# Depthwise-convolution row loading one block ahead in half-width tiles, with reordered matmuls in the solve and chain and smaller scratch in the RWKV groups

A Trainium2 kernel in Tile, reviewed for correctness before it was run.

## The reference

~~~python
import jax, jax.numpy as jnp
from jax import lax
import numpy as np
D_MODEL = 1024
BATCH = 1
SEQ = 512
DEPTH = 1
CHUNK = 64
CONV_WIDTH = 31
CONV_DIM = D_MODEL
RWKV_DIM = D_MODEL
RWKV_HEAD = 64
RWKV_HEADS = RWKV_DIM // RWKV_HEAD
DECAY_LORA = 64
AAA_LORA = 64
GATE_LORA = 128
D_FF = 4 * D_MODEL
N_BRANCH = 2
RMS_EPS = 1e-6
LN_EPS = 1e-5
GN_EPS = 64e-5
RWKV_COLS = 3 * RWKV_DIM + DECAY_LORA + AAA_LORA + GATE_LORA
IN_COLS = 2 * CONV_DIM + RWKV_COLS + N_BRANCH * D_MODEL
kernel_name = 'hybrid_conformer_rwkv7_adaln_block'
def rms_norm(x, gain):
    xf = x.astype(jnp.float32)
    y = xf * lax.rsqrt(jnp.mean(xf * xf, axis=-1, keepdims=True) + RMS_EPS)
    return (y * gain.astype(jnp.float32)).astype(x.dtype)
def layer_norm(x, gain, bias):
    xf = x.astype(jnp.float32)
    mu = jnp.mean(xf, axis=-1, keepdims=True)
    var = jnp.mean(jnp.square(xf - mu), axis=-1, keepdims=True)
    y = (xf - mu) * lax.rsqrt(var + LN_EPS)
    return (y * gain.astype(jnp.float32) + bias.astype(jnp.float32)).astype(x.dtype)
def modulate(h, shift, scale):
    return h * (1.0 + scale[:, None, :]) + shift[:, None, :]
def conformer_conv(u, conv_w, conv_b, ln_g, ln_b, w_pw, b_pw):
    za, zb = jnp.split(u, 2, axis=-1)
    z = za * jax.nn.sigmoid(zb)
    z = lax.conv_general_dilated(
        z, conv_w[:, None, :].astype(z.dtype), window_strides=(1,),
        padding=[(CONV_WIDTH - 1, 0)],
        dimension_numbers=('NWC', 'WIO', 'NWC'),
        feature_group_count=CONV_DIM) + conv_b
    z = jax.nn.silu(layer_norm(z, ln_g, ln_b))
    return z @ w_pw + b_pw
def rwkv7_scan(r, w, k, v, a, b):
    bsz, _, h, n = r.shape
    def step(S, inp):
        r_t, w_t, k_t, v_t, a_t, b_t = inp
        Sa = jnp.einsum('bhij,bhj->bhi', S, a_t)
        S = S * w_t[:, :, None, :] + Sa[..., None] * b_t[:, :, None, :] + v_t[..., None] * k_t[:, :, None, :]
        y = jnp.einsum('bhij,bhj->bhi', S, r_t)
        return S, y
    xs = tuple(jnp.moveaxis(t, 1, 0) for t in (r, w, k, v, a, b))
    S0 = jnp.zeros((bsz, h, n, n), jnp.float32)
    _, ys = lax.scan(step, S0, xs)
    return jnp.moveaxis(ys, 0, 1)
def rwkv7_mix(u, mix, w0, w2, a0, a2, g2, k_k, k_a, r_k, gn_g, gn_b, w_o):
    bsz, t, _ = u.shape
    u_prev = jnp.pad(u, ((0, 0), (1, 0), (0, 0)))[:, :-1]
    u = u + mix * (u_prev - u)
    r, k, v, xw, xa, xg = jnp.split(
        u, [RWKV_DIM, 2 * RWKV_DIM, 3 * RWKV_DIM, 3 * RWKV_DIM + DECAY_LORA,
            3 * RWKV_DIM + DECAY_LORA + AAA_LORA], axis=-1)
    w_log = -jax.nn.softplus(-(w0 + jnp.tanh(xw) @ w2)) - 0.5
    decay = jnp.exp(-jnp.exp(w_log.astype(jnp.float32)))
    a = jax.nn.sigmoid(a0 + xa @ a2)
    g = jax.nn.sigmoid(xg) @ g2
    hs = (bsz, t, RWKV_HEADS, RWKV_HEAD)
    kk = (k * k_k).astype(jnp.float32).reshape(hs)
    kk = kk / jnp.maximum(jnp.linalg.norm(kk, axis=-1, keepdims=True), 1e-12)
    k = k * (1.0 + (a - 1.0) * k_a)
    r_h, k_h, v_h = r.reshape(hs), k.reshape(hs), v.reshape(hs)
    a_h = a.astype(jnp.float32).reshape(hs)
    y = rwkv7_scan(r_h.astype(jnp.float32), decay.reshape(hs), k_h.astype(jnp.float32),
                   v_h.astype(jnp.float32), -kk, kk * a_h)
    mu = jnp.mean(y, axis=-1, keepdims=True)
    var = jnp.mean(jnp.square(y - mu), axis=-1, keepdims=True)
    y = ((y - mu) * lax.rsqrt(var + GN_EPS)).reshape(bsz, t, RWKV_DIM)
    y = (y * gn_g.astype(jnp.float32) + gn_b.astype(jnp.float32)).astype(u.dtype)
    bonus = (jnp.sum(r_h * k_h * r_k, axis=-1, keepdims=True) * v_h).reshape(bsz, t, RWKV_DIM)
    return ((y + bonus) * g) @ w_o
def hybrid_layer(x, c, w_ada, b_ada, g_norm1, w_in, conv_w, conv_b, conv_ln_g, conv_ln_b,
                 w_conv_pw, b_conv_pw, rwkv_mix, rwkv_w0, rwkv_w2, rwkv_a0, rwkv_a2, rwkv_g2,
                 rwkv_k_k, rwkv_k_a, rwkv_r_k, rwkv_gn_g, rwkv_gn_b, w_rwkv_o, w_out,
                 g_norm2, w_ff1, w_ff2):
    mod = jax.nn.silu(c) @ w_ada + b_ada
    shift1, scale1, gate1, shift2, scale2, gate2 = jnp.split(mod, 6, axis=-1)
    h = modulate(rms_norm(x, g_norm1), shift1, scale1)
    u = h @ w_in
    u_conv, u_rwkv, u_gate = jnp.split(u, [2 * CONV_DIM, 2 * CONV_DIM + RWKV_COLS], axis=-1)
    y_conv = conformer_conv(u_conv, conv_w, conv_b, conv_ln_g, conv_ln_b, w_conv_pw, b_conv_pw)
    y_rwkv = rwkv7_mix(u_rwkv, rwkv_mix, rwkv_w0, rwkv_w2, rwkv_a0, rwkv_a2, rwkv_g2,
                       rwkv_k_k, rwkv_k_a, rwkv_r_k, rwkv_gn_g, rwkv_gn_b, w_rwkv_o)
    g_conv, g_rwkv = jnp.split(jax.nn.sigmoid(u_gate), N_BRANCH, axis=-1)
    merged = g_conv * y_conv + g_rwkv * y_rwkv
    x = x + gate1[:, None, :] * (merged @ w_out)
    h2 = modulate(rms_norm(x, g_norm2), shift2, scale2)
    ff = jnp.square(jax.nn.relu(h2 @ w_ff1)) @ w_ff2
    return x + gate2[:, None, :] * ff
def setup_inputs(seed: int = 0) -> dict:
    key = jax.random.key(seed)
    ks = iter(jax.random.split(key, 40))
    f32 = jnp.float32
    L, D = DEPTH, D_MODEL
    def nrm(shape, scale):
        return jax.random.normal(next(ks), shape, f32) * scale
    return {
        'x': nrm((BATCH, SEQ, D), 1.0),
        'c': nrm((BATCH, D), 1.0),
        'w_ada': nrm((L, D, 6 * D), 0.5 * D ** -0.5),
        'b_ada': nrm((L, 6 * D), 0.01),
        'g_norm1': 1.0 + nrm((L, D), 0.02),
        'w_in': nrm((L, D, IN_COLS), D ** -0.5),
        'conv_w': nrm((L, CONV_WIDTH, CONV_DIM), CONV_WIDTH ** -0.5),
        'conv_b': nrm((L, CONV_DIM), 0.01),
        'conv_ln_g': 1.0 + nrm((L, CONV_DIM), 0.02),
        'conv_ln_b': nrm((L, CONV_DIM), 0.01),
        'w_conv_pw': nrm((L, CONV_DIM, D), CONV_DIM ** -0.5),
        'b_conv_pw': nrm((L, D), 0.01),
        'rwkv_mix': jax.random.uniform(next(ks), (L, RWKV_COLS), f32),
        'rwkv_w0': jax.random.uniform(next(ks), (L, RWKV_DIM), f32, -6.0, 1.0),
        'rwkv_w2': nrm((L, DECAY_LORA, RWKV_DIM), 0.5 * DECAY_LORA ** -0.5),
        'rwkv_a0': nrm((L, RWKV_DIM), 0.5),
        'rwkv_a2': nrm((L, AAA_LORA, RWKV_DIM), AAA_LORA ** -0.5),
        'rwkv_g2': nrm((L, GATE_LORA, RWKV_DIM), GATE_LORA ** -0.5),
        'rwkv_k_k': 0.85 + nrm((L, RWKV_DIM), 0.05),
        'rwkv_k_a': 1.0 + nrm((L, RWKV_DIM), 0.05),
        'rwkv_r_k': nrm((L, RWKV_HEADS, RWKV_HEAD), 0.1),
        'rwkv_gn_g': 1.0 + nrm((L, RWKV_DIM), 0.02),
        'rwkv_gn_b': nrm((L, RWKV_DIM), 0.01),
        'w_rwkv_o': nrm((L, RWKV_DIM, D), RWKV_DIM ** -0.5),
        'w_out': nrm((L, D, D), D ** -0.5),
        'g_norm2': 1.0 + nrm((L, D), 0.02),
        'w_ff1': nrm((L, D, D_FF), D ** -0.5),
        'w_ff2': nrm((L, D_FF, D), D_FF ** -0.5),
        'g_final': 1.0 + nrm((D,), 0.02),
    }
def reference(x, c, w_ada, b_ada, g_norm1, w_in, conv_w, conv_b, conv_ln_g, conv_ln_b,
              w_conv_pw, b_conv_pw, rwkv_mix, rwkv_w0, rwkv_w2, rwkv_a0, rwkv_a2, rwkv_g2,
              rwkv_k_k, rwkv_k_a, rwkv_r_k, rwkv_gn_g, rwkv_gn_b, w_rwkv_o, w_out,
              g_norm2, w_ff1, w_ff2, g_final):
    for l in range(DEPTH):
        x = hybrid_layer(x, c, w_ada[l], b_ada[l], g_norm1[l], w_in[l], conv_w[l], conv_b[l],
                         conv_ln_g[l], conv_ln_b[l], w_conv_pw[l], b_conv_pw[l], rwkv_mix[l],
                         rwkv_w0[l], rwkv_w2[l], rwkv_a0[l], rwkv_a2[l], rwkv_g2[l], rwkv_k_k[l],
                         rwkv_k_a[l], rwkv_r_k[l], rwkv_gn_g[l], rwkv_gn_b[l], w_rwkv_o[l],
                         w_out[l], g_norm2[l], w_ff1[l], w_ff2[l])
    return rms_norm(x, g_final)
_first_inputs = setup_inputs
def setup_inputs(seed=0):
    import zlib
    import numpy as np
    out = dict(_first_inputs(seed))
    spreads = {}
    factors = {'b_ada': 3.737,
     'g_norm1': 8.0,
     'conv_b': 200.0,
     'conv_ln_g': 200.0,
     'conv_ln_b': 200.0,
     'b_conv_pw': 200.0,
     'rwkv_w2': 64.0,
     'rwkv_a0': 3.477,
     'rwkv_k_k': 200.0,
     'rwkv_k_a': 7.461,
     'rwkv_gn_g': 200.0,
     'rwkv_gn_b': 200.0,
     'g_norm2': 51.072,
     'g_final': 20.377,
     'conv_w': 7.179,
     'w_conv_pw': 6.041,
     'rwkv_w0': 8.0}
    for name, (base, spread) in spreads.items():
        noise = np.random.default_rng([zlib.crc32(name.encode()), seed]).standard_normal(out[name].shape)
        drawn = base * np.exp(spread * noise) if base else spread * noise
        out[name] = __import__('jax').numpy.asarray(drawn.astype(out[name].dtype))
    for name, factor in factors.items():
        out[name] = (out[name] * factor).astype(out[name].dtype)
    return out
_narrow_inputs = setup_inputs
def setup_inputs(seed=0):
    out = dict(_narrow_inputs(seed))
    wider = {'conv_ln_g': 3.76,
     'conv_ln_b': 7.1,
     'b_conv_pw': 12.0,
     'rwkv_k_k': 12.0,
     'rwkv_gn_g': 12.0,
     'rwkv_gn_b': 12.0,
     'g_final': 3.05}
    for name, times in wider.items():
        mean = out[name].mean()
        out[name] = (mean + times * (out[name] - mean)).astype(out[name].dtype)
    return out
_drawn_inputs = setup_inputs
def setup_inputs(seed=0):
    import zlib
    import numpy as np
    out = dict(_drawn_inputs(seed))
    spreads = {}
    factors = {'rwkv_gn_b': 3.303}
    for name, (base, spread) in spreads.items():
        noise = np.random.default_rng([zlib.crc32(name.encode()), seed]).standard_normal(out[name].shape)
        drawn = base * np.exp(spread * noise) if base else spread * noise
        out[name] = __import__('jax').numpy.asarray(drawn.astype(out[name].dtype))
    for name, factor in factors.items():
        out[name] = (out[name] * factor).astype(out[name].dtype)
    return out
~~~

## The kernel before

This version passed the check below.

Parts that the change does not touch are left out, as marked.

~~~python
from contextlib import ExitStack, contextmanager
import concourse.bass as bass
import concourse.tile as tile
from concourse import mybir
from concourse._compat import with_exitstack
F32 = mybir.dt.float32
F32R = mybir.dt.float32r
AF = mybir.ActivationFunctionType
ALU = mybir.AluOpType
AX = mybir.AxisListType
PSUM = bass.MemoryType.PSUM
P = 128
T = 512
D = 1024
KC = 8
C = 64
NCH = 8
TAPS = 31
TQ, TG = 4, 8
WINDOWS = ("tctcgg|g", "tctcgg|tg", "tcgc|tggg", "tggg|ggg")
FORWARD = {
    "k": (10, 10, 10, 10), "solve": (127, 153, 48, -153), "window": (0, 7, -47, -43), "chain": (-98, 348, 51, 37),
    "post": (64, 3, 0, 359), "between": (49, 49, 49, 49), "norm": (300,), "silu": (-100,), "amid": (500,),
}
PREP_AT = (0, 6)
SOLVE_AT = (1, 13, 13, 13)
NORM_AT, NORM_STEP = 63, 9
POST_AT = 5
EARLY = 2
PAD = TAPS
ZW = PAD + T
ZS = T + TQ * (TG - 1)
KAPPA = 0.6065306597126334
VEC = {}
_n = 0
for _name, _w in (
    ("c", 8), ("b_ada", 48), ("g_norm1", 8), ("conv_b", 8), ("ln_g", 8), ("ln_b", 8), ("b_pw", 8),
    ("mix", 26), ("w0", 8), ("a0", 8), ("k_k", 8), ("k_a", 8), ("r_k", 8), ("gn_g", 8), ("gn_b", 8),
    ("g_norm2", 8), ("g_final", 8), ("conv_w", 8 * TQ * TG),
):
    VEC[_name] = (_n, _w)
    _n += _w
NVEC = _n
CST = {}
_n = 0
for _name, _w in (("e4", 512), ("ident", 128), ("gmask", 128), ("blk32", 32), ("stk", 32), ("blk", 128)):
    CST[_name] = (_n, _w)
    _n += _w
NCST = _n
@with_exitstack
def tile_block(ctx: ExitStack, tc: tile.TileContext, xT, vec, cst, x0, w_ada, w_in, w2a2, g2w,
               w_pw, w_o, w_out, w_ff1, w_ff2, out):
    nc = tc.nc
    sb = ctx.enter_context(tc.tile_pool(name="sb", bufs=1))
    pools = {}
    ps = ctx.enter_context(tc.tile_pool(name="ps", bufs=1, space=PSUM))
    dve, act, pool, pe = nc.vector, nc.scalar, nc.gpsimd, nc.tensor
    cnt = [0]
    def nm(s):
        cnt[0] += 1
        return f"{s}{cnt[0]}"
    @contextmanager
    def forward(section, g=0, shift=True):
        off = FORWARD[section][g]
        if not off:
            yield
            return
        with tc.high_priority(offset=off):
            a = tc.cur_priority
            yield
            n = tc.cur_priority - a
        if shift:
            tc.cur_priority += n
    A2 = {"BK", "Pt", "s4", "X", "tm", "TT", "kk", "co", "w2t"}
    def t2k(shape=(P, T), dt=F32, tag="t2k", bufs=9):
        home = sb if tag == "t2k" else pools["A2" if tag in A2 else "A"]
        return home.tile(list(shape), dt, name=nm(tag), tag=tag, bufs=bufs)
    def b8(dt=F32, shape=(P, 4, T)):
        return sb.tile(list(shape), dt, name=nm("b8"), tag="b8", bufs=4)
    def g8(dt=F32, shape=(P, 4, T)):
        return pools["B"].tile(list(shape), dt, name=nm("g8"), tag="g8", bufs=8)
    def psum(tag, bufs, shape=(P, T), name=None):
        return ps.tile(list(shape), F32, name=nm(name or tag), tag=tag, bufs=bufs)
    def pmisc(shape=(P, T), name="misc"):
        return psum("misc", 2, shape, name)
    vt = sb.tile([P, NVEC], F32, name="vt")
    ct = sb.tile([P, NCST - P], F32, name="ct")
    def V(name, j=0, w=1):
        o = VEC[name][0] + j
        return vt[:, o:o + w]
    def K(name):
        o, w = CST[name]
        return ct[:, o:o + w]
    ident, gmask, blk32, stk = (K(n) for n in ("ident", "gmask", "blk32", "stk"))
    ones = sb.tile([P, P], F32, name="ones")
    pool.memset(ones, 1.0)
    cmask = sb.tile([P, T], F32, name="cmask")
# ... lines 98 to 100 left out
    cols = sb.tile([P, 136], F32, name="cols")
# ... lines 102 to 110 left out
    def ada_sum(m, half, pieces, alloc, home):
        c0 = m * D + half * 512
        acc = home.tile([P, 512], F32, name=nm("asum"), tag="asum", bufs=2)
        kc, first = 0, True
        for n in pieces:
            wa = alloc(n)
            nc.sync.dma_start(wa, w_ada[kc * P:(kc + n) * P, c0:c0 + 512].rearrange("(k p) c -> p k c", p=P))
            for i in range(n):
                if first:
                    dve.tensor_scalar(acc, wa[:, i, :], csil[:, kc:kc + 1], None, ALU.mult)
                    first = False
                else:
                    dve.scalar_tensor_tensor(acc, wa[:, i, :], csil[:, kc:kc + 1], acc, ALU.mult, ALU.add)
                kc += 1
        return acc
    def ada_col(m, half, acc):
        pc, b = pmisc((P, 4)), m * 8 + half * 4
        for j in range(4):
            pe.matmul(pc[:, j:j + 1], acc[:, j * P:(j + 1) * P], ones[:, 0:1], start=True, stop=True)
        dve.tensor_tensor(ada[:, b:b + 4], pc, V("b_ada", b, 4), ALU.add)
    def rms_sum(src, ssum, kc):
        if kc == 0:
            act.activation(ssum, src, AF.Square)
        else:
            sq = sb.tile([P, T], F32, name=nm("nsq"), tag="nsq", bufs=2)
            act.activation(sq, src, AF.Square)
            dve.tensor_tensor(ssum, ssum, sq, ALU.add)
    def bcast_rows(dst, rows):
        for q in range(4):
            pe.matmul(dst[:, q * P:(q + 1) * P], e4[:, q, :], rows, start=True, stop=True)
    def rms_rows(pq, sq, start, stop):
        for q in range(4):
            pe.matmul(pq[32 * q:32 * q + 32, :], ones[:, 0:32], sq[:, q * P:(q + 1) * P], start=start, stop=stop,
                      tile_position=(0, 32 * q))
    def rms_finish(ssum, ei):
        pq = pmisc((P, P))
        rms_rows(pq, ssum, True, True)
        return rms_tail(pq, ei)
    def rms_tail(pq, ei):
        rt = sb.tile([P, P], F32, name=nm("nrm"), tag="nrm", bufs=1)
# ... lines 151 to 154 left out
        return pr
    def pair(al=None):
        t = [(al or b8)(F32R) for _ in range(2)]
        return lambda kc: t[kc // 4][:, kc % 4, :]
    last, last_low, dense_log = [None], [None], []
    def wload(src, r0, c0, own=None):
        raw = sb.tile([P, KC, P], F32, name=nm("raw"), tag="raw", bufs=2)
        nc.sync.dma_start(raw, src[r0:r0 + D, c0:c0 + P].rearrange("(k p) c -> p k c", p=P))
        wH, wL = ((own or sb).tile([P, KC, P], F32R, name=nm(n), tag="e" + n if own else n, bufs=2) for n in ("wH", "wL"))
        act.copy(wH, raw)
        last_low[0] = pool.tensor_tensor(wL, raw, wH, ALU.subtract)
        return wH, wL, raw
    def wmul(w, aH, aL):
        wH, wL, raw = w
        acc, steps = psum("mm", 3), []
        for kc in range(KC):
            steps.append(pe.matmul(acc, wH[:, kc, :], aH(kc), start=kc == 0, stop=False))
            steps.append(pe.matmul(acc, wH[:, kc, :], aL(kc), start=False, stop=False))
            steps.append(pe.matmul(acc, wL[:, kc, :], aH(kc), start=False, stop=kc == KC - 1))
        last[0] = steps[-1]
        dense_log.append(steps)
        return acc
    def dense(src, r0, c0, aH, aL):
        return wmul(wload(src, r0, c0), aH, aL)
    def after_dense():
        return tc.issue_after(last[0].ins)
    @contextmanager
    def amid(n, d=-1):
        with forward("amid", shift=False), tc.issue_after(dense_log[d][n].ins):
            yield
    def shift_mul(raw, col, eng):
        with tc.issue_after(last_low[0].ins):
            eng.tensor_tensor(raw, raw, col.unsqueeze(2).to_broadcast([P, KC, P]), ALU.mult)
        return raw
    def chunk_sum(raw):
        red = t2k((P, P))
        dve.reduce_sum(red, raw.rearrange("p k c -> p c k"), AX.X)
        return red
    def shift_col(dst, raw, col, eng):
        red = chunk_sum(shift_mul(raw, col, eng))
        with after_dense():
# ... lines 196 to 202 left out
    mid = stM.enter_context(tc.tile_pool(name="mid", bufs=1))
    st0 = ExitStack()
    start = st0.enter_context(tc.tile_pool(name="start", bufs=1))
    order = ExitStack()
    order.enter_context(tc.manual_schedule())
    xt = [start.tile([P, 4, T], F32, name=nm("xb"), tag="xb", bufs=2) for i in range(2)]
# ... lines 209 to 215 left out
    def wa_load(m, half, pieces, homes=()):
        c0, kc, r = m * D + half * 512, 0, []
        for n in pieces:
            wa = homes[kc // 4][:, kc % 4:kc % 4 + n] if homes else start.tile([P, n, 512], F32, name=nm("wa"), tag="wa", bufs=5)
# ... lines 220 to 222 left out
        return r
    def wa_sum(acc, rows, kcs, first=False):
        for kc in kcs:
            if first:
# ... lines 227 to 230 left out
    def wa_acc():
        return start.tile([P, 512], F32, name=nm("asum"), tag="asum", bufs=2)
# ... lines 233 to 239 left out
    gal = lambda dt: start.tile([P, 4, T], dt, name=nm("g8"), tag="g8", bufs=4)
    gH, gL = pair(gal), pair(gal)
    early = [D, 0, D + P, P]
    ew = [tuple((sb if n < 2 and i < 2 else start).tile([P, KC, P], dt, name=nm("ew"), tag=tag if n < 2 and i < 2 else "e" + tag,
# ... lines 244 to 246 left out
    eacc_p = [psum("mm", 3) for i in range(3)] + [psum("Y", 1)]
    def early_load(half):
        for (wH, wL, raw), c0 in zip(ew, early):
            nc.sync.dma_start(raw[:, half * 4:half * 4 + 4], w_in[half * 512:half * 512 + 512, c0:c0 + P].rearrange("(k p) c -> p k c", p=P))
    def early_high(i, half):
        k = slice(half * 4, half * 4 + 4)
        act.copy(ew[i][0][:, k], ew[i][2][:, k])
    def early_low(i, half, eng):
        wH, wL, raw = ew[i]
        k = slice(half * 4, half * 4 + 4)
# ... lines 257 to 263 left out
    def early_rows(kc):
        for i in range(4):
            early_mul(i, (kc,))
    def scale(half, pcs):
        b, o = slice(8 + half * 4, 12 + half * 4), slice(half * 4, half * 4 + 4)
        for i, pc in enumerate(pcs):
# ... lines 270 to 278 left out
    for kc in range(KC):
        sq = sb.tile([P, T], F32, name=nm("nsq"), tag="nsq", bufs=2)
# ... lines 281 to 331 left out
    for kc in range(6):
        act.activation(w00[kc], w00[kc], AF.Copy, scale=csil[:, kc:kc + 1])
        if kc:
            pool.tensor_tensor(s00, s00 if kc > 1 else w00[0], w00[kc], ALU.add)
    dve.tensor_scalar(mix1, V("mix", 0, 26), -1.0, 1.0, ALU.mult, ALU.add)
    dve.tensor_scalar(ka1, V("k_a", 0, 8), -1.0, 1.0, ALU.mult, ALU.add)
    wa_sum(s01, w01, range(KC), True)
    wa_sum(s00, w00, (6, 7))
    eacc, zs = [], {}
    nc.sync.dma_start(ct[:, 512:], cst[:, 512:NCST - P])
    blk = start.tile([P, P], F32, name="blk")
    nc.sync.dma_start(blk, cst[:, NCST - P:])
    R0 = 2 * D
    pc = pmisc((P, 8))
    for i in range(4):
# ... lines 347 to 350 left out
        if i % 2:
            zs[i // 2] = mid.tile([P, ZW], F32, name=nm("z"), tag="z", bufs=2)
            pool.memset(zs[i // 2][:, 0:PAD], 0.0)
            ea = zs[i // 2][:, PAD:]
        else:
            ea = t2k()
        eacc.append(ea)
        if i < 3:
            act.copy(ea, eacc_p[i])
        if i < 2:
            lw = [] if i == 0 else lw
            lw.append(wload(w_in, 0, R0 + 3 * D + i * P, own=start if i else None))
    dve.tensor_tensor(ada[:, 0:8], pc, V("b_ada", 0, 8), ALU.add)
    hH, hL = pair(), pair()
    lacc = [psum("mm", 3) for i in range(2)]
    rows = []
    def h_row(kc):
        t = t2k()
        if kc % 2:
            act.activation(t, x0f(kc), AF.Identity, scale=G1[:, kc:kc + 1], bias=ada[:, kc:kc + 1])
        else:
            dve.tensor_scalar(t, x0f(kc), G1[:, kc:kc + 1], ada[:, kc:kc + 1], ALU.mult, ALU.add)
        rows.append(t)
    def low_rank_mul(i, kc):
        acc, (wH, wL, raw) = lacc[i], lw[i]
        pe.matmul(acc, wH[:, kc, :], hH(kc), start=kc == 0, stop=False)
        pe.matmul(acc, wL[:, kc, :], hH(kc), start=False, stop=False)
        last[0] = pe.matmul(acc, wH[:, kc, :], hL(kc), start=False, stop=kc == KC - 1)
    h_row(0)
    h_row(1)
    for kc in range(KC):
        act.copy(hH(kc), rows[kc])
        if kc + 2 < KC:
            h_row(kc + 2)
        dve.tensor_tensor(hL(kc), rows[kc], hH(kc), ALU.subtract)
        low_rank_mul(0, kc)
        if kc < 5:
# ... lines 388 to 393 left out
    blkr = mid.tile([P, P], F32R, name="blkr")
    act.copy(blkr, blk)
    csum = mid.tile([P, T], F32, name="csum")
    dram = ctx.enter_context(tc.tile_pool(name="dram", bufs=1, space=bass.MemoryType.DRAM))
    conv_d = [dram.tile([P, T], F32, name=f"conv{j}", tag=f"conv{j}") for j in range(KC)]
    z_d = [dram.tile([P, ZW], F32, name=f"z{j}", tag=f"z{j}") for j in range(KC)]
    def conv_out(p, z):
        nc.sync.dma_start(z_d[p], z)
    xwa = t2k()
    sgx = mid.tile([P, T], F32, name="sgx")
    shifted(lacc[0], xwa, 24)
    act.activation(xwa[0:64, :], xwa[0:64, :], AF.Tanh)
    XW, XA = (mid.tile([P, T], F32R, name=n) for n in ("XW", "XA"))
# ... lines 407 to 418 left out
    ecol = cols[:, 112:116]
    act.copy(ecol, pcol)
    for p in range(2):
        act.activation(eacc[2 * p], eacc[2 * p], AF.Sigmoid, bias=ecol[:, 2 * p:2 * p + 1])
        za = eacc[2 * p + 1]
        dve.scalar_tensor_tensor(za, za, ecol[:, 2 * p + 1:2 * p + 2], eacc[2 * p], ALU.add, ALU.mult)
        conv_out(p, zs[p])
    st0.close()
    def conv_in(p):
        acc_b = w_in_block(D + p * P)
        sz = t2k(tag="cv", bufs=2)
        act.activation(sz, acc_b, AF.Sigmoid)
        z = mid.tile([P, ZW], F32, name=nm("z"), tag="z", bufs=2)
        pool.memset(z[:, 0:PAD], 0.0)
        acc_a = w_in_block(p * P)
        dve.tensor_tensor(z[:, PAD:], acc_a, sz, ALU.mult)
        return z
    def conv_rows(p):
        zr = pools["A2"].tile([P, 4, ZS], F32, name=nm("zr"), tag="zr", bufs=1)
        src = z_d[p].rearrange("(q c) x -> c q x", c=32)
        for j in range(TQ):
            nc.sync.dma_start(zr[32 * j:32 * j + 32], src[:, :, j:j + ZS])
        wd = sb.tile([P, 4, TG, 32], F32, name=nm("raw"), tag="raw", bufs=2)
        w = V("conv_w", p * TQ * TG, TQ * TG).rearrange("p (q g) -> p q g", g=TG)
        for q in range(4):
            dve.tensor_tensor(wd[:, q], stk.unsqueeze(1).to_broadcast([P, TG, 32]), w[:, q].unsqueeze(2).to_broadcast([P, TG, 32]), ALU.mult)
        return zr, wd
    def conv_taps(p):
        zr, wd = conv_rows(p)
        acc, steps = psum("mm", 3), []
        for g in range(TG):
            for q in range(4):
                steps.append(pe.matmul(acc[32 * q:32 * q + 32], wd[:, q, g], zr[:, q, TQ * g:TQ * g + T], start=g == 0, stop=g == TG - 1,
                                       tile_position=(0, 32 * q)))
        last[0] = steps[-1]
        o = csum if p == 0 else sb.tile([P, T], F32, name=nm("nsq"), tag="nsq", bufs=2)
        act.activation(o, acc, AF.Identity, bias=V("conv_b", p))
        nc.sync.dma_start(conv_d[p], o)
        if p:
            pool.tensor_tensor(csum, csum, o, ALU.add)
    NB = 2
    yo_d = [dram.tile([P, T], F32, name=f"yo{j}", tag=f"yo{j}") for j in range(KC)]
    vb_d = [dram.tile([P, T], F32, name=f"vb{j}", tag=f"vb{j}") for j in range(KC)]
    def r3(ap):
        return ap.rearrange("p (c t) -> p c t", t=C)
    def atile(tag, shape, bufs=1):
        return pools["A2" if tag in A2 else "A"].tile(list(shape), F32, name=nm(tag), tag=tag, bufs=bufs)
    class Grp:
        pass
    def group_k(g):
        G = Grp()
        blocks = [g * NB + b for b in range(NB)]
        G.k, G.a, G.sg, G.vb = [], [], [], []
        pss = pmisc((P, NB, P), "ss")
        def low_rank(p):
            w2t = pools["A2"].tile([P, 2, P], F32, name=nm("w2t"), tag="w2t", bufs=1)
            nc.sync.dma_start(w2t, w2a2[:, :, p * P:(p + 1) * P])
            w2H = pools["A2"].tile([P, 2, P], F32R, name=nm("w2H"), tag="w2H", bufs=1)
            w2L = pools["A2"].tile([P, P], F32R, name=nm("w2L"), tag="w2L", bufs=1)
            act.copy(w2H, w2t)
            for i in range(2):
                o = slice(64 * i, 64 * i + 64)
                dve.tensor_tensor(w2L[o], w2t[o, i], w2H[o, i], ALU.subtract)
            with after_dense():
                pw, pa = pmisc(name="pw"), pmisc(name="pa")
                for i, (dst, X) in enumerate(((pw, XW), (pa, XA))):
                    o = slice(64 * i, 64 * i + 64)
                    pe.matmul(dst, w2H[:, i], X, start=True, stop=False)
                    pe.matmul(dst, w2L[o], X[o], start=False, stop=True)
            sg = t2k()
            act.activation(sg, pw, AF.Sigmoid, bias=V("w0", p))
            a = t2k()
            act.activation(a, pa, AF.Sigmoid, bias=V("a0", p))
            G.sg.append(sg)
            G.a.append(a)
        for b, p in enumerate(blocks):
            k = t2k(tag="kk", bufs=2)
            shifted(w_in_block(R0 + D + p * P), k, 8 + p)
            G.k.append(k)
            low_rank(p)
        for b, p in enumerate(blocks):
            sq = t2k()
            act.activation(sq, G.k[b], AF.Square, scale=V("k_k", p))
            with after_dense():
                for q in range(4):
                    pe.matmul(pss[32 * q:32 * q + 32, b, :], blk32, sq[:, q * P:(q + 1) * P], start=True, stop=True,
                              tile_position=(0, 32 * q))
        rn = t2k((P, NB, P), tag="rn", bufs=1)
        G.sqrt = act.activation(rn, pss, AF.Sqrt)
        dve.tensor_scalar(rn, rn, 1e-12, None, ALU.max)
        dve.reciprocal(rn, rn)
        G.rn = rn
        return G
    def group_prep(g, G):
        blocks = [g * NB + b for b in range(NB)]
        G.AR = atile("AR", (P, NB, NCH, 2 * C))
        G.UV = atile("UV", (P, NB, NCH, 2, C))
        G.bkT = atile("bkT", (P, NB, NCH, 2, C))
        G.G = atile("G", (P, NB, 2, NCH, P))
        G.PC = atile("PC", (P, NB, NCH), 2)
        Pts, Pis, BKs, kps = [], [], [], []
        for b, p in enumerate(blocks):
            cum = G.sg[b]
            dve.tensor_tensor_scan(cum, cmask, cum, 0.0, ALU.mult, ALU.add)
            Pt = atile("Pt", (P, NCH, C + 1), 2)
            pool.memset(Pt[:, :, 0:1], 1.0)
            with tc.issue_after(G.sqrt.ins):
# ... lines 526 to 528 left out
            with tc.issue_after(G.sqrt.ins):
                act.activation(Pi, cum, AF.Exp, scale=KAPPA)
            Pts.append(Pt)
            Pis.append(Pi)
        def decay_k(b, p):
            k, a = G.k[b], G.a[b]
# ... lines 535 to 540 left out
            BK = atile("BK", (P, NCH, 3 * C), 2)
# ... lines 542 to 548 left out
            act.copy(BK[64:128, :, 2 * C:3 * C], BK[64:128, :, 0:C])
            BKs.append(BK)
            kps.append(kp)
        def load_r(b, p):
            r = t2k()
# ... lines 554 to 562 left out
        def products(b, p, r, v):
            BK = BKs[b]
            for cq in range(2):
                pt = pmisc((P, 4, 2, C), "bkt")
                for i in range(4):
                    pe.transpose(pt[:, i].rearrange("p e t -> p (e t)"), BK[:, cq * 4 + i, 0:2 * C], ident)
                cs = slice(cq * 4, cq * 4 + 4)
                act.copy(G.bkT[:, b, cs, 0, :], pt[:, :, 0, :])
                act.copy(G.bkT[0:64, b, cs, 1, :], pt[64:128, :, 1, :])
# ... lines 572 to 584 left out
            pool.tensor_tensor(rL, r, rH, ALU.subtract)
            G.bonus.append((rH, rL, v))
            pv = pmisc((P, 4, 2, C), "pv")
            for i in range(4):
# ... lines 589 to 592 left out
        rs, vs, G.bonus = [], [], []
        rs.append(load_r(0, blocks[0]))
        decay_k(0, blocks[0])
        mul_r(0, blocks[0], rs[0])
        vs.append(load_v(0, blocks[0]))
        decay_k(1, blocks[1])
        rs.append(load_r(1, blocks[1]))
        mul_r(1, blocks[1], rs[1])
        vs.append(load_v(1, blocks[1]))
        with amid(PREP_AT[0]):
            products(0, blocks[0], rs[0], vs[0])
        with (amid(PREP_AT[1]) if g < 2 else after_dense()):
            products(1, blocks[1], rs[1], vs[1])
        with after_dense():
            group_bonus(g, G, 0)
    def group_bonus(g, G, b):
        rH, rL, v = G.bonus[b]
        pb = pmisc(name="bonus")
        pe.matmul(pb, blkr, rH, start=True, stop=False)
        pe.matmul(pb, blkr, rL, start=False, stop=True)
        dve.tensor_tensor(v, pb, v, ALU.mult)
        nc.sync.dma_start(vb_d[g * NB + b], v)
    def group_solve(G):
        U = NB * NCH
        AD = atile("s4", (P, 2, NB, NCH, 32), 2)
# ... lines 618 to 621 left out
        AT = atile("s4", (P, 32, 32), 2)
        dve.transpose(AT, AD.rearrange("p h b c t -> p t (h b c)"))
        X = atile("X", (P, 32, 16))
        nc.sync.dma_start(X, x0.rearrange("p (t c) -> p t c", c=16))
        tmp = atile("tm", (P, 144))
        for s in range(31):
            n, w = 31 - s, s // 2 + 1
            tv = tmp[:, 0:n * w].rearrange("p (t c) -> p t c", c=w)
            dve.tensor_tensor(tv, AT[:, s + 1:32, s].unsqueeze(2).to_broadcast([P, n, w]),
                              X[:, s, 0:w].unsqueeze(1).to_broadcast([P, n, w]), ALU.mult)
            dve.tensor_tensor(X[:, s + 1:32, 0:w], X[:, s + 1:32, 0:w], tv, ALU.add)
        Xf = atile("s4", (P, 32, 16, 2), 2)
        act.copy(Xf[:, :, :, 0], X)
        dve.stream_shuffle(Xf[:, :, :, 1], X, [(i + 16) % 32 for i in range(32)])
        Xv = Xf.rearrange("p t c h -> p t (c h)")
        T1 = atile("s4", (P, 32, 32), 2)
        dve.transpose(T1.rearrange("p u c -> p c u"), Xv.rearrange("p t c -> p c t"))
        TT = atile("TT", (P, 32, 32))
        G.solved = dve.transpose(TT.rearrange("p u t -> p t u"), Xv)
        for q in range(4):
            d, e = q % 2, 1 - q // 2
            act.copy(G.G[32 * q:32 * q + 32, :, e, :, 32 * d:32 * d + 32],
                     TT[32 * q:32 * q + 32, 0:U, :].rearrange("p (b c) t -> p b c t", b=NB))
        G.T1, G.TT = T1, TT
    def group_solve2(G):
        U = NB * NCH
        T1, TT = G.T1, G.TT
        W = atile("s4", (P, U, 32), 2)
        pw = pmisc((P, U, 32), "sW")
        px = pmisc((P, NB, NCH, 32), "sX")
        for lo in (0, 64):
            e = 1 - lo // 64
            for u in range(U):
                pe.matmul(pw[lo + 32:lo + 64, u, :], G.G[lo:lo + 32, u // NCH, e, u % NCH, 32:64], T1[lo:lo + 32, u, :],
                          start=True, stop=True, tile_position=(lo, lo + 32))
            act.copy(W[lo + 32:lo + 64], pw[lo + 32:lo + 64])
            for u in range(U):
                pe.matmul(px[lo:lo + 32, u // NCH, u % NCH, :], W[lo + 32:lo + 64, u, :], TT[lo + 32:lo + 64, u, :],
                          start=True, stop=True, tile_position=(lo + 32, lo))
            act.copy(G.G[lo:lo + 32, :, e, :, 32:64], px[lo:lo + 32])
    def group_chain(G):
        Y = atile("Yt", (P, NCH // 2, NB, 2, C))
        S = None
        heads = [(b, e) for b in range(NB) for e in range(2)]
        for c in range(NCH):
            pf = psum("ch", 2, (P, NB, C))
            for b, e in heads:
                lo, ot = 64 * e, 64 * (1 - e)
                if S is not None:
                    pe.matmul(pf[ot:ot + 64, b, :], G.AR[lo:lo + 64, b, c, 0:C], S[lo:lo + 64, b, :],
                              start=True, stop=False)
                pe.matmul(pf[ot:ot + 64, b, :], G.G[lo:lo + 64, b, e, c, 0:C], G.UV[lo:lo + 64, b, c, e, :],
                          start=S is None, stop=True)
            Fs = atile("F", (P, NB, C), 2)
            act.copy(Fs, pf)
            pu = psum("ch", 2, (P, NB, C))
            for b, e in heads:
                ot = 64 * (1 - e)
                pe.matmul(pu[ot:ot + 64, b, :], G.G[ot:ot + 64, b, e, c, 0:C], Fs[ot:ot + 64, b, :],
                          start=True, stop=True)
            act.copy(G.UV[64:128, :, c, 0, :], pu[64:128])
            dve.tensor_copy(G.UV[0:64, :, c, 1, :], pu[0:64])
            if c < NCH - 1:
                pn = psum("ch", 2, (P, NB, C))
                for b, e in heads:
                    lo = 64 * e
                    pe.matmul(pn[lo:lo + 64, b, :], G.bkT[:, b, c, e, :], G.UV[:, b, c, e, :], start=True, stop=True)
                Sn = atile("S", (P, NB, C), 2)
                pcb = G.PC[:, :, c].unsqueeze(2).to_broadcast([P, NB, C])
                if S is None:
                    dve.tensor_tensor(Sn, pn, pcb, ALU.mult)
                else:
                    sp = atile("sp", (P, NB, C))
                    dve.tensor_tensor(sp, pn, S, ALU.add)
                    dve.tensor_tensor(Sn, sp, pcb, ALU.mult)
            if c % 2 == 1:
                py = psum("Y", 1, (P, NB, 2, C))
                for b in range(NB):
                    for cc in (c - 1, c):
                        o = py[64 * (cc % 2):64 * (cc % 2) + 64, b]
                        if cc:
                            pe.matmul(o, G.AR[:, b, cc, C:2 * C], Sd[cc % 3][:, b], start=True, stop=False)
                        for e in range(2):
                            pe.matmul(o[:, e, :], G.G[:, b, e, cc, C:2 * C], G.UV[:, b, cc, e, :], start=not cc, stop=not cc or e == 1)
                act.copy(Y[:, c // 2], py)
            if c < NCH - 1:
                S = Sn
                for e in range(2):
                    act.copy(Sd[(c + 1) % 3][64 * e:64 * e + 64, :, e, :], S[64 * e:64 * e + 64])
        return Y
    def group_post(g, G, Y):
        N = NCH * NB
        Yv = Y.rearrange("p c b e i -> p (c b e) i")
        st = atile("st", (P, 4, N))
        dve.reduce_sum(st[:, 0, :], Yv, AX.X)
        dve.tensor_scalar(st[:, 0, :], st[:, 0, :], 1.0 / C, None, ALU.mult)
        dve.tensor_tensor(Yv, Yv, st[:, 0, :].unsqueeze(2).to_broadcast([P, N, C]), ALU.subtract)
        sq = atile("sq", (P, N, C))
        act.activation(sq, Yv, AF.Square)
        dve.reduce_sum(st[:, 1, :], sq, AX.X)
        act.activation(st[:, 2, :], st[:, 1, :], AF.Sqrt, scale=1.0 / C, bias=eps[:, 2:3])
        dve.reciprocal(st[:, 3, :], st[:, 2, :])
        dve.tensor_tensor(Yv, Yv, st[:, 3, :].unsqueeze(2).to_broadcast([P, N, C]), ALU.mult)
        for b in range(NB):
            p = g * NB + b
            o = t2k(tag="vb", bufs=2)
            nc.sync.dma_start(o, vb_d[p])
            G.vb.append(o)
            pt = pmisc(name="post")
            for c in range(NCH // 2):
                pe.transpose(pt[:, c * P:(c + 1) * P], Y[:, c, b].rearrange("p e i -> p (e i)"), ident)
            dve.scalar_tensor_tensor(o, pt, V("gn_g", p), o, ALU.mult, ALU.add)
            g2t = sb.tile([P, P], F32, name=nm("nrm"), tag="nrm", bufs=1)
            nc.sync.dma_start(g2t, g2w[:, p * P:(p + 1) * P])
            pg = pmisc(name="g2")
            pe.matmul(pg, g2t, sgx, start=True, stop=True)
            dve.scalar_tensor_tensor(o, o, V("gn_b", p), pg, ALU.add, ALU.mult)
            if g < 3:
                nc.sync.dma_start(yo_d[p], o)
    stA, stA2 = ExitStack(), ExitStack()
    pools["A"] = stA.enter_context(tc.tile_pool(name="rwkv", bufs=1))
    pools["A2"] = stA2.enter_context(tc.tile_pool(name="rwkv2", bufs=1))
    GT0 = R0 + 3 * D + 2 * P
    gate_d = [dram.tile([P, T], F32, name=f"gate{j}", tag=f"gate{j}") for j in range(16)]
    def gate_in(j):
        t = t2k(tag="cv", bufs=2)
        act.activation(t, w_in_block(GT0 + j * P), AF.Sigmoid)
        nc.sync.dma_start(gate_d[j], t)
    def gate_out(j):
        t = t2k()
        nc.sync.dma_start(t, gate_d[j])
        return t
    def window(items):
        for kind in items:
            if kind == "g":
                gate_in(next(blocks_g))
                continue
            if kind == "t":
                conv_taps(next(blocks_t))
                continue
            j = next(blocks_c)
            conv_out(j, conv_in(j))
    blocks_c, blocks_g, blocks_t = iter(range(2, 8)), iter(range(16)), iter(range(8))
    Sd = [pools["A"].tile([P, NB, 2, C], F32, name=f"Sd{i}") for i in range(3)]
    for t in Sd:
        pool.memset(t, 0.0)
    with forward("k", 0):
        G = group_k(0)
    group_prep(0, G)
    for g in range(4):
        with forward("solve", g):
            group_solve(G)
        win = WINDOWS[g].split("|")
        lnb = 4 if g == 3 else 1
        for i in range(lnb):
            with forward("window", g):
                window(win[0][i:i + 1])
            if i == 0:
                with after_dense():
                    group_bonus(g, G, 1)
        if g == 3:
            with forward("norm"):
                steps = sum(dense_log[-3:], [])
                pm = pmisc(name="mean")
                pe.matmul(pm, ones, csum, start=True, stop=True)
# ... lines 787 to 790 left out
                for j in range(KC):
                    ct8.append(t2k())
                    nc.sync.dma_start(ct8[j], conv_d[j])
                for j in range(KC):
                    t = ct8[j]
                    pool.tensor_tensor(t, t, mean, ALU.subtract)
                    sq = sb.tile([P, T], F32, name=nm("nsq"), tag="nsq", bufs=2)
                    act.activation(sq, t, AF.Square)
                    with tc.issue_after(steps[min(NORM_AT + j * NORM_STEP, len(steps) - 1)].ins):
                        rms_rows(pq, sq, j == 0, j == KC - 1)
                plr = sb.tile([P, T], F32, name=nm("nsq"), tag="nsq", bufs=2)
                act.copy(plr, rms_tail(pq, 1))
        with forward("window", g):
            window(win[0][lnb:])
        with amid(SOLVE_AT[g]):
            group_solve2(G)
        if g == 3:
            stA2.close()
        with forward("chain", g):
            Y = group_chain(G)
        if g == 3:
            break
        with forward("between", g):
            window(win[1])
        with forward("k", g + 1):
            Gn = group_k(g + 1)
        group_prep(g + 1, Gn)
        with forward("post", g):
            group_post(g, G, Y)
        G = Gn
    window(win[1])
    stC = ExitStack()
    cpool = stC.enter_context(tc.tile_pool(name="convh", bufs=1))
    cal = lambda dt: cpool.tile([P, 4, T], dt, name=nm("c8"), tag="c8", bufs=4)
    cH, cL = pair(cal), pair(cal)
    with forward("silu"):
        for j in range(KC):
            t = ct8[j]
# ... lines 829 to 832 left out
    adac = lambda n: cpool.tile([P, n, 512], F32, name=nm("adac"), tag="adac", bufs=2)
    for j in range(KC):
# ... lines 835 to 837 left out
        acc = dense(w_pw, 0, j * P, cH, cL)
        dve.scalar_tensor_tensor(gt, acc, V("b_pw", j), gt, ALU.add, ALU.mult)
        nc.sync.dma_start(gate_d[j], gt)
        if j in (0, 2):
            if j == 0:
                sums = []
            sums.append(ada_sum(2, j // 2, (1,) * 8, adac, cpool))
        if j == 4:
            with after_dense():
                for half in range(2):
                    ada_col(2, half, sums[half])
            s40 = ada_sum(4, 0, (1,) * 8, adac, cpool)
        if j == 7:
# ... lines 851 to 853 left out
    for j in range(KC):
        if j < 6:
            t = t2k()
            nc.sync.dma_start(t, yo_d[j])
        else:
            t = G.vb[j - 6]
# ... lines 860 to 864 left out
    pools["B"] = ctx.enter_context(tc.tile_pool(name="late", bufs=1))
    adan = lambda n: pools["B"].tile([P, n, 512], F32, name=nm("adaw"), tag="adaw", bufs=2)
    mH, mL = pair(g8), pair(g8)
    x1t = [pools["B"].tile([P, 4, T], F32, name=nm("x1"), tag="x1", bufs=2) for i in range(2)]
    x1 = lambda j: x1t[j // 4][:, j % 4, :]
    for j in range(KC):
        gt, m1 = gate_out(8 + j), gate_out(j)
        acc = dense(w_o, 0, j * P, yH, yL)
        dve.tensor_tensor(gt, acc, gt, ALU.mult)
        dve.tensor_tensor(gt, gt, m1, ALU.add)
        act.copy(mH(j), gt)
        dve.tensor_tensor(mL(j), gt, mH(j), ALU.subtract)
        if j == 1:
            s41 = ada_sum(4, 1, (4, 4), adan, pools["B"])
        if j == 3:
            with after_dense():
# ... lines 881 to 889 left out
    for j in range(KC):
# ... lines 891 to 897 left out
        if j == 3:
# ... lines 899 to 902 left out
            for f in range(EARLY):
                raw = pools["B"].tile([P, KC, P], F32, name=nm("kraw"), tag="kraw", bufs=EARLY)
                nc.sync.dma_start(raw, w_ff1[:, f * P:(f + 1) * P].rearrange("(k p) c -> p k c", p=P))
                reds.append(shift_mul(raw, ada[:, 24:32], pool))
    rH, rL = pair(g8), pair(g8)
    def relu2(f, src, bias=None):
        t = t2k()
        if bias is None:
# ... lines 911 to 964 left out
    for half in range(2):
# ... lines 966 to 972 left out
        sq = sb.tile([P, 256], F32, name=nm("nsq"), tag="nsq", bufs=2)
# ... lines 974 to 979 left out
        rt = sb.tile([P, 64], F32, name=nm("nrm"), tag="nrm", bufs=1)
# ... lines 981 to 993 left out
_INS = ["xT", "vec", "cst", "x0", "w_ada", "w_in", "w2a2", "g2w", "w_pw", "w_o", "w_out", "w_ff1", "w_ff2"]
# ... lines 995 to 1011 left out
def _layout(inputs):
# ... lines 1013 to 1015 left out
    I = {k: np.asarray(v) for k, v in inputs.items()}
# ... lines 1017 to 1031 left out
def kernel(**inputs):
# ... lines 1033 to 1038 left out
    for name in _INS:
        a = np.ascontiguousarray(laid[name])
        arrays[f"in_{name}_dram"] = a
        args.append(nc.dram_tensor(f"in_{name}_dram", a.shape, mybir.dt.from_np(a.dtype), kind="ExternalInput").ap())
    args.append(nc.dram_tensor("out_0_dram", (D, T), F32, kind="ExternalOutput").ap())
# ... lines 1044 to 1048 left out
~~~

## The change

The convolution's shifted rows and its weight tile are now fetched one block ahead. `conv_taps(p)` uses the rows held in `rows_of[0]`, then issues `conv_rows(p + 1)` at raised priority, so the loads and the weight build hide behind other work. The rows are split into two half-width tiles so that both buffers fit in the same space. The solve and chain matmuls are interleaved over independent array tiles, and scratch tiles (`sq`, `sp`) are dropped or moved to the shared tag to pay for the new buffers.

~~~diff
--- before.py
+++ after.py
@@ -19,18 +19,19 @@
 TQ, TG = 4, 8
 WINDOWS = ("tctcgg|g", "tctcgg|tg", "tcgc|tggg", "tggg|ggg")
 FORWARD = {
     "k": (10, 10, 10, 10), "solve": (127, 153, 48, -153), "window": (0, 7, -47, -43), "chain": (-98, 348, 51, 37),
-    "post": (64, 3, 0, 359), "between": (49, 49, 49, 49), "norm": (300,), "silu": (-100,), "amid": (500,),
+    "post": (64, 3, 0, 359), "between": (49, 49, 49, 49), "norm": (300,), "silu": (-100,), "amid": (500,), "rows": (300,),
 }
 PREP_AT = (0, 6)
 SOLVE_AT = (1, 13, 13, 13)
 NORM_AT, NORM_STEP = 63, 9
 POST_AT = 5
 EARLY = 2
 PAD = TAPS
 ZW = PAD + T
-ZS = T + TQ * (TG - 1)
+TH = T // 2
+ZS = TH + TQ * (TG - 1)
 KAPPA = 0.6065306597126334
 VEC = {}
 _n = 0
 for _name, _w in (
@@ -70,8 +71,9 @@
             yield
             n = tc.cur_priority - a
         if shift:
             tc.cur_priority += n
+    rows_of = [None]
     A2 = {"BK", "Pt", "s4", "X", "tm", "TT", "kk", "co", "w2t"}
     def t2k(shape=(P, T), dt=F32, tag="t2k", bufs=9):
         home = sb if tag == "t2k" else pools["A2" if tag in A2 else "A"]
         return home.tile(list(shape), dt, name=nm(tag), tag=tag, bufs=bufs)
@@ -433,25 +435,31 @@
         acc_a = w_in_block(p * P)
         dve.tensor_tensor(z[:, PAD:], acc_a, sz, ALU.mult)
         return z
     def conv_rows(p):
-        zr = pools["A2"].tile([P, 4, ZS], F32, name=nm("zr"), tag="zr", bufs=1)
-        src = z_d[p].rearrange("(q c) x -> c q x", c=32)
-        for j in range(TQ):
-            nc.sync.dma_start(zr[32 * j:32 * j + 32], src[:, :, j:j + ZS])
-        wd = sb.tile([P, 4, TG, 32], F32, name=nm("raw"), tag="raw", bufs=2)
+        src, zr = z_d[p].rearrange("(q c) x -> c q x", c=32), []
+        for half in range(2):
+            zr.append(pools["A2"].tile([P, 4, ZS], F32, name=nm("zr"), tag="zr", bufs=2))
+            for j in range(TQ):
+                o = j + half * TH
+                nc.sync.dma_start(zr[half][32 * j:32 * j + 32], src[:, :, o:o + ZS])
+        wd = pools["A2"].tile([P, 4, TG, 32], F32, name=nm("wd"), tag="wd", bufs=1)
         w = V("conv_w", p * TQ * TG, TQ * TG).rearrange("p (q g) -> p q g", g=TG)
         for q in range(4):
             dve.tensor_tensor(wd[:, q], stk.unsqueeze(1).to_broadcast([P, TG, 32]), w[:, q].unsqueeze(2).to_broadcast([P, TG, 32]), ALU.mult)
         return zr, wd
     def conv_taps(p):
-        zr, wd = conv_rows(p)
-        acc, steps = psum("mm", 3), []
-        for g in range(TG):
-            for q in range(4):
-                steps.append(pe.matmul(acc[32 * q:32 * q + 32], wd[:, q, g], zr[:, q, TQ * g:TQ * g + T], start=g == 0, stop=g == TG - 1,
-                                       tile_position=(0, 32 * q)))
-        last[0] = steps[-1]
+        zr, wd = rows_of[0]
+        acc = psum("mm", 3)
+        for half in range(2):
+            o = slice(half * TH, half * TH + TH)
+            for g in range(TG):
+                for q in range(4):
+                    last[0] = pe.matmul(acc[32 * q:32 * q + 32, o], wd[:, q, g], zr[half][:, q, TQ * g:TQ * g + TH], start=g == 0,
+                                        stop=g == TG - 1, tile_position=(0, 32 * q))
+        if p + 1 < KC:
+            with forward("rows", shift=False):
+                rows_of[0] = conv_rows(p + 1)
         o = csum if p == 0 else sb.tile([P, T], F32, name=nm("nsq"), tag="nsq", bufs=2)
         act.activation(o, acc, AF.Identity, bias=V("conv_b", p))
         nc.sync.dma_start(conv_d[p], o)
         if p:
@@ -648,17 +656,20 @@
         T1, TT = G.T1, G.TT
         W = atile("s4", (P, U, 32), 2)
         pw = pmisc((P, U, 32), "sW")
         px = pmisc((P, NB, NCH, 32), "sX")
-        for lo in (0, 64):
-            e = 1 - lo // 64
-            for u in range(U):
+        los = ((0, 1), (64, 0))
+        for u in range(U):
+            for lo, e in los:
                 pe.matmul(pw[lo + 32:lo + 64, u, :], G.G[lo:lo + 32, u // NCH, e, u % NCH, 32:64], T1[lo:lo + 32, u, :],
                           start=True, stop=True, tile_position=(lo, lo + 32))
+        for lo, e in los:
             act.copy(W[lo + 32:lo + 64], pw[lo + 32:lo + 64])
-            for u in range(U):
+        for u in range(U):
+            for lo, e in los:
                 pe.matmul(px[lo:lo + 32, u // NCH, u % NCH, :], W[lo + 32:lo + 64, u, :], TT[lo + 32:lo + 64, u, :],
                           start=True, stop=True, tile_position=(lo + 32, lo))
+        for lo, e in los:
             act.copy(G.G[lo:lo + 32, :, e, :, 32:64], px[lo:lo + 32])
     def group_chain(G):
         Y = atile("Yt", (P, NCH // 2, NB, 2, C))
         S = None
@@ -690,19 +701,19 @@
                 pcb = G.PC[:, :, c].unsqueeze(2).to_broadcast([P, NB, C])
                 if S is None:
                     dve.tensor_tensor(Sn, pn, pcb, ALU.mult)
                 else:
-                    sp = atile("sp", (P, NB, C))
-                    dve.tensor_tensor(sp, pn, S, ALU.add)
-                    dve.tensor_tensor(Sn, sp, pcb, ALU.mult)
+                    dve.tensor_tensor(Sn, pn, S, ALU.add)
+                    dve.tensor_tensor(Sn, Sn, pcb, ALU.mult)
             if c % 2 == 1:
                 py = psum("Y", 1, (P, NB, 2, C))
                 for b in range(NB):
-                    for cc in (c - 1, c):
-                        o = py[64 * (cc % 2):64 * (cc % 2) + 64, b]
+                    os = [(cc, py[64 * (cc % 2):64 * (cc % 2) + 64, b]) for cc in (c - 1, c)]
+                    for cc, o in os:
                         if cc:
                             pe.matmul(o, G.AR[:, b, cc, C:2 * C], Sd[cc % 3][:, b], start=True, stop=False)
-                        for e in range(2):
+                    for e in range(2):
+                        for cc, o in os:
                             pe.matmul(o[:, e, :], G.G[:, b, e, cc, C:2 * C], G.UV[:, b, cc, e, :], start=not cc, stop=not cc or e == 1)
                 act.copy(Y[:, c // 2], py)
             if c < NCH - 1:
                 S = Sn
@@ -715,11 +726,12 @@
         st = atile("st", (P, 4, N))
         dve.reduce_sum(st[:, 0, :], Yv, AX.X)
         dve.tensor_scalar(st[:, 0, :], st[:, 0, :], 1.0 / C, None, ALU.mult)
         dve.tensor_tensor(Yv, Yv, st[:, 0, :].unsqueeze(2).to_broadcast([P, N, C]), ALU.subtract)
-        sq = atile("sq", (P, N, C))
-        act.activation(sq, Yv, AF.Square)
-        dve.reduce_sum(st[:, 1, :], sq, AX.X)
+        for i in range(0, N, N // 2):
+            sq = t2k((P, N // 2, C))
+            act.activation(sq, Yv[:, i:i + N // 2], AF.Square)
+            dve.reduce_sum(st[:, 1, i:i + N // 2], sq, AX.X)
         act.activation(st[:, 2, :], st[:, 1, :], AF.Sqrt, scale=1.0 / C, bias=eps[:, 2:3])
         dve.reciprocal(st[:, 3, :], st[:, 2, :])
         dve.tensor_tensor(Yv, Yv, st[:, 3, :].unsqueeze(2).to_broadcast([P, N, C]), ALU.mult)
         for b in range(NB):
@@ -764,8 +776,9 @@
     blocks_c, blocks_g, blocks_t = iter(range(2, 8)), iter(range(16)), iter(range(8))
     Sd = [pools["A"].tile([P, NB, 2, C], F32, name=f"Sd{i}") for i in range(3)]
     for t in Sd:
         pool.memset(t, 0.0)
+    rows_of[0] = conv_rows(0)
     with forward("k", 0):
         G = group_k(0)
     group_prep(0, G)
     for g in range(4):
~~~

## The check

The check is the build for the chip, then a run in the instruction-level simulator with its race detector on. The run must end, and the outputs must be finite and agree with the reference within bounds. The ways it can end:

A. it passes
B. a data race: two accesses to the same memory (SBUF, PSUM or DRAM) that nothing orders, a PSUM bank conflict among them
C. a semaphore race: a wait that different increments can meet, or an increment or clear that is not ordered with a wait and can change what the wait sees
D. deadlock or hang: instructions wait on each other for ever, whether the build finds the cycle, the simulator stops, or the run times out
E. NaN or inf turns up in an output or on the way
F. wrong values: finite, but they differ from the reference by more than the check allows
G. a read of memory that was never written or still holds another tile's data, or an access out of bounds
H. the build refuses the kernel: no space, an operand or instruction that the hardware rules do not allow, or a check of the builder such as low-precision accumulation
I. the chip stops the program with an error

## The review, before the run

**DRAM rows `z_d` (highest risk).** `z_d[p]` is written only by `conv_out(p, ...)`. Blocks 0 and 1 are stored before the groups start, and blocks 2 to 7 are stored by the "c" items of `WINDOWS`. It is read by `conv_rows(p)`.

Before the change that read sat inside the "t" item for p. Now `conv_taps(p)` issues `rows_of[0] = conv_rows(p + 1)`, so `z_d[p + 1]` must already be stored when item t(p) is traced. `WINDOWS` is unchanged. Walking it:

- Before the groups: `conv_rows(0)`, with z0 and z1 stored.
- g=0, "tctcgg|g": t0 fetches 1 (stored). c2. t1 fetches 2 (stored). c3.
- g=1, "tctcgg|tg": t2 fetches 3 (stored). c4. t3 fetches 4 (stored). c5. t4 fetches 5 (stored).
- g=2, "tcgc|tggg": **t5 fetches 6, but c6 is the next item, so `z_d[6]` has no writer yet.** c6, g, c7 follow. t6 fetches 7 (stored).
- g=3: t7 fetches nothing.

The extra "t" in g=1's second part uses up the lead of the stores. With the old code t6 came after c6, so the order was legal.

Tile derives dependencies from trace order. It therefore sees eight DMA reads of `z_d[6]` followed by a write, which at best makes `conv_out(6)` wait for the reads. Nothing makes the reads wait for the store. `forward("rows", shift=False)` changes priority only and cannot create that edge.

`z_d` is a DRAM pool tile with its own tag and no other initialisation. The read is thus of memory that was never written. If it were let through, the rows would be NaN, and `conv_d[6]`, `csum` and the layer norm would all carry it.

**Row and weight slots.** `zr` has two slots per tag, one per half. `wd` has one, and its next write is issued after the matmuls that read it. `stA2.close()` comes after t7. Safe.

**Indices.** ZS = 256 + 28 = 284. The last tap slice ends at 28 + 256 = 284. The last source slice ends at 3 + 256 + 284 = 543 = ZW. Safe.

**Space.** Two `zr` tiles take 9088 bytes against 8640, and `wd` adds 4096. Removing `sq` (4096) and `sp` (512) leaves 64 bytes less than before. `sq` halves are 8·64·4 = 2048 bytes, equal to the `t2k` slot.

**Convolution PSUM.** Half 1's `start=g == 0` clears the written-bits of a bank quadrant that half 0 also used. By the Trainium skill's PSUM page only bits are cleared, not data, and half 0's groups are complete. The four q groups lie in different quadrants. Safe.

**`group_solve2`.** The interleaved matmuls write quadrants 1 and 3 of `pw`, then 0 and 2 of `px`. Each is a single start/stop matmul. The copies come after the matmuls that they read. Safe.

**`group_chain`.** In `py` the two `cc` values occupy partitions 0–63 and 64–127, so a start in one cannot clear the bits of the other. Each group keeps its order: AR, then e=0, then e=1. For `cc == 0` each e is a complete single matmul. Safe.

**`Sn` in place.** It has two buffers and `S` is the other one. The arithmetic is unchanged. Safe.

**`group_post`.** Halves of 8 cover N = 16, and the reduction writes matching columns of `st`. Using `t2k` adds pressure on nine slots, which leaves a small ordering risk.

**Least trust.** The prefetch in `conv_taps(5)`: it asks for block 6 one item before block 6 is produced. The remaining doubt is how this is reported: as an unwritten read, as NaN downstream, or as a build-time refusal or cycle.

A 3%, B 2%, C 1%, D 9%, E 18%, F 2%, G 57%, H 7%, I 1%.

Forecast: G.

## The result

The version produced NaN or inf.

~~~text
NonfiniteError: z6_562 has 36352 nan elements, 100%
~~~

## The repair

A later version passed the same check. Against the failing version:

~~~diff
--- before.py
+++ after.py
@@ -66,19 +66,19 @@
         if not off:
             yield
             return
         with tc.high_priority(offset=off):
             a = tc.cur_priority
             yield
             n = tc.cur_priority - a
         if shift:
             tc.cur_priority += n
-    rows_of = [None]
+    rows_of, written, done = [None], [0], [0]
     A2 = {"BK", "Pt", "s4", "X", "tm", "TT", "kk", "co", "w2t"}
     def t2k(shape=(P, T), dt=F32, tag="t2k", bufs=9):
         home = sb if tag == "t2k" else pools["A2" if tag in A2 else "A"]
         return home.tile(list(shape), dt, name=nm(tag), tag=tag, bufs=bufs)
     def b8(dt=F32, shape=(P, 4, T)):
         return sb.tile(list(shape), dt, name=nm("b8"), tag="b8", bufs=4)
     def g8(dt=F32, shape=(P, 4, T)):
         return pools["B"].tile(list(shape), dt, name=nm("g8"), tag="g8", bufs=8)
     def psum(tag, bufs, shape=(P, T), name=None):
@@ -395,18 +395,19 @@
     order.close()
     blkr = mid.tile([P, P], F32R, name="blkr")
     act.copy(blkr, blk)
     csum = mid.tile([P, T], F32, name="csum")
     dram = ctx.enter_context(tc.tile_pool(name="dram", bufs=1, space=bass.MemoryType.DRAM))
     conv_d = [dram.tile([P, T], F32, name=f"conv{j}", tag=f"conv{j}") for j in range(KC)]
     z_d = [dram.tile([P, ZW], F32, name=f"z{j}", tag=f"z{j}") for j in range(KC)]
     def conv_out(p, z):
         nc.sync.dma_start(z_d[p], z)
+        written[0] = p + 1
     xwa = t2k()
     sgx = mid.tile([P, T], F32, name="sgx")
     shifted(lacc[0], xwa, 24)
     act.activation(xwa[0:64, :], xwa[0:64, :], AF.Tanh)
     XW, XA = (mid.tile([P, T], F32R, name=n) for n in ("XW", "XA"))
     low = t2k()
     act.copy(XW[0:64], xwa[0:64])
     act.copy(XA[64:128], xwa[64:128])
     dve.tensor_tensor(low[0:64], xwa[0:64], XW[0:64], ALU.subtract)
@@ -441,30 +442,33 @@
             zr.append(pools["A2"].tile([P, 4, ZS], F32, name=nm("zr"), tag="zr", bufs=2))
             for j in range(TQ):
                 o = j + half * TH
                 nc.sync.dma_start(zr[half][32 * j:32 * j + 32], src[:, :, o:o + ZS])
         wd = pools["A2"].tile([P, 4, TG, 32], F32, name=nm("wd"), tag="wd", bufs=1)
         w = V("conv_w", p * TQ * TG, TQ * TG).rearrange("p (q g) -> p q g", g=TG)
         for q in range(4):
             dve.tensor_tensor(wd[:, q], stk.unsqueeze(1).to_broadcast([P, TG, 32]), w[:, q].unsqueeze(2).to_broadcast([P, TG, 32]), ALU.mult)
         return zr, wd
+    def next_rows(p):
+        if rows_of[0] is None and p < written[0]:
+            with forward("rows", shift=False):
+                rows_of[0] = conv_rows(p)
     def conv_taps(p):
         zr, wd = rows_of[0]
         acc = psum("mm", 3)
         for half in range(2):
             o = slice(half * TH, half * TH + TH)
             for g in range(TG):
                 for q in range(4):
                     last[0] = pe.matmul(acc[32 * q:32 * q + 32, o], wd[:, q, g], zr[half][:, q, TQ * g:TQ * g + TH], start=g == 0,
                                         stop=g == TG - 1, tile_position=(0, 32 * q))
-        if p + 1 < KC:
-            with forward("rows", shift=False):
-                rows_of[0] = conv_rows(p + 1)
+        rows_of[0], done[0] = None, p + 1
+        next_rows(p + 1)
         o = csum if p == 0 else sb.tile([P, T], F32, name=nm("nsq"), tag="nsq", bufs=2)
         act.activation(o, acc, AF.Identity, bias=V("conv_b", p))
         nc.sync.dma_start(conv_d[p], o)
         if p:
             pool.tensor_tensor(csum, csum, o, ALU.add)
     NB = 2
     yo_d = [dram.tile([P, T], F32, name=f"yo{j}", tag=f"yo{j}") for j in range(KC)]
     vb_d = [dram.tile([P, T], F32, name=f"vb{j}", tag=f"vb{j}") for j in range(KC)]
     def r3(ap):
@@ -763,27 +767,28 @@
         t = t2k()
         nc.sync.dma_start(t, gate_d[j])
         return t
     def window(items):
         for kind in items:
             if kind == "g":
                 gate_in(next(blocks_g))
                 continue
             if kind == "t":
-                conv_taps(next(blocks_t))
+                conv_taps(done[0])
                 continue
             j = next(blocks_c)
             conv_out(j, conv_in(j))
-    blocks_c, blocks_g, blocks_t = iter(range(2, 8)), iter(range(16)), iter(range(8))
+            next_rows(done[0])
+    blocks_c, blocks_g = iter(range(2, 8)), iter(range(16))
     Sd = [pools["A"].tile([P, NB, 2, C], F32, name=f"Sd{i}") for i in range(3)]
     for t in Sd:
         pool.memset(t, 0.0)
-    rows_of[0] = conv_rows(0)
+    next_rows(0)
     with forward("k", 0):
         G = group_k(0)
     group_prep(0, G)
     for g in range(4):
         with forward("solve", g):
             group_solve(G)
         win = WINDOWS[g].split("|")
         lnb = 4 if g == 3 else 1
         for i in range(lnb):
~~~

## Which parts matter

Each of these was run through the same check:

- only the part of the repair at lines 75 to 75 (from `rows_of = [None]`) of the failing version: produced NaN or inf, as before
- the repair without its part at lines 459 to 461 (from `if p + 1 < KC:`) of the failing version: produced NaN or inf ("NonfiniteError: conv1_549 has 65536 nan elements, 100%")

## Why

**The fault.** After the change, `conv_taps(p)` asks for the next block's rows as soon as its own matmuls are traced:

`rows_of[0] = conv_rows(p + 1)`

`conv_rows(p + 1)` reads `z_d[p + 1]`. The only writer of that tile is `conv_out`, which the "c" items call for blocks 2 to 7. The change moves every read one block earlier, but `WINDOWS` is unchanged.

**Counting the items.** Blocks 0 and 1 are stored before the groups.

- g=0, "tctcgg|g": t0 reads 1, c2 stores 2, t1 reads 2, c3 stores 3.
- g=1, "tctcgg|tg": t2 reads 3, c4, t3 reads 4, c5, t4 reads 5.
- g=2, "tcgc|tggg": t5 reads 6, and only then does c6 store 6.

Up to t4 each block was stored before it was read. The extra "t" in g=1 uses up the last of that lead, so at t5 the read of `z_d[6]` comes before any write to it.

Dependencies follow the order in which the code is traced, so no edge makes the read wait for the later store. `forward("rows", shift=False)` sets priority only.

**The message.** `z_d` tiles are named `f"z{j}"`, so `z6` is `z_d[6]`. One DMA in `conv_rows` takes `src[:, :, o:o + ZS]`, which is 32 × 4 × 284 = 36352 elements. That is exactly the count reported, at 100%. A whole `z_d` tile would be 128 × 543 = 69504. The simulator therefore stopped at the source of one half-width row load. `z_d[6]`, float32 DRAM never written, reads as NaN there. Which of the eight loads of block 6 it was is not shown.

**What repairs it.** `conv_out` records `written[0] = p + 1`. `next_rows(p)` loads only if `p < written[0]` and no rows are held. `conv_taps` drops its rows, sets `done[0]`, and tries the next block. `window` tries again after each `conv_out`.

At t5, `next_rows(6)` finds `written[0]` equal to 6 and declines. c6 raises it to 7, and the retry loads block 6 after its store has been traced. t6 then loads block 7, since 7 < 8. This is a cure: the store now precedes the read, so the ordinary dependency exists.

**What the runs of parts decide.** The part at `rows_of = [None]` alone still produced NaN, because it only declares the counters.

Without the part at `if p + 1 < KC:` the run also failed, but on `conv1_549`. By the code this is a different fault. `done[0]` is never advanced, so every "t" item calls `conv_taps(0)` and `conv_d[1]` is never written. `nc.sync.dma_start(ct8[j], conv_d[j])` then reads it: 128 × 512 = 65536 elements, the count reported. So this part is needed together with `conv_taps(done[0])`. That run does not itself test the read of `z_d[6]`.

Dropping `blocks_t` for `done[0]` is bookkeeping. The retry in `window` looks necessary, since otherwise t6 would unpack `None`; not run on its own.

**Not involved.** The half-width tiles, the `wd` tile, `group_solve2`, `group_chain` and `group_post` are the same in the passing version.

## On a chip

Yes: nothing would make the row loads of block 6 wait for the store of `z_d[6]`, so they would fetch whatever that DRAM held. Unless that happened to be the right rows, the convolution of block 6 would be wrong, and through `csum` the layer norm over all channels too, quite possibly with finite values and no error. This rests on the code; no chip run is shown.

## The review in hindsight

The review found the cause and put it in the right place: "**t5 fetches 6, but c6 is the next item, so `z_d[6]` has no writer yet.**" The walk through `WINDOWS` decided it. It then chose G at 57% and gave E 18%, so the cause was right and the letter was wrong.

Its sentence "If it were let through, the rows would be NaN" was right. What went astray is the weighing: it took "an unwritten read" to be the likelier report, with "NaN downstream" as another, and did not expect NaN to be reported at the read itself. The code argued against a refusal over another tile's bytes. Each `z_d` tile is a DRAM tile of its own in the kernel's one DRAM pool, so no earlier tile's bytes could be in it. That left plain unwritten DRAM, which this simulator fills with NaN and here, for a float32 load, reported as NaN at the DMA's source.

The areas it marked safe are unchanged in the passing version.

## What to carry to other kernels

When a load is moved one step ahead of its use, walk the whole schedule and check that the producer of each block is traced before the new place of the read, above all where the pattern of items is uneven. Raised priority cannot supply a missing dependency: a read traced before the only write is not ordered after it. Divide the element count in a tool message by the shapes in the code; here 32 × 4 × 284 points to the half-width row loads in `conv_rows`, though not to which of the eight. When part of a repair fails with the same kind of error, check which tensor it names, since it may be a new fault.
